# A change to a kernel

A Trainium2 kernel in Tile. Each change is traced through the code before it is run; then its result is given, and at the end why.

## The inputs

From the reference program:

~~~python
D_MODEL = 1024
BATCH = 1
SEQ = 1024
DEPTH = 2
GRID_W = 64
CTX_LEN = 256
BRANCH = 256
MIX_WIDTH = 4 * BRANCH
CONV_K = 3
ATT_HEADS = 4
ATT_KV_HEADS = 2
HEAD_DIM = 64
ROPE_THETA = 10000.0
Q_BLOCK = 128
HG_HEADS = 4
HG_DK = BRANCH // HG_HEADS
HG_DV = BRANCH // HG_HEADS
HG_CHUNK = 64
FN_GROUPS = 4
FN_DIM = BRANCH // FN_GROUPS
EPS = 1e-6
IN_SPLITS = (256, 256, 256, 256,
             256, 128, 128, 256,
             256, 256, 256, 256, 256,
             256, 256)
IN_COLS = 3584
DEPTH_2 = 1
N_ATTN_HEADS = 16
QK_NOPE_DIM = 64
QK_ROPE_DIM = 32
V_HEAD_DIM = 64
Q_LORA_RANK = 384
KV_LORA_RANK = 256
ATTN_SCALE = (QK_NOPE_DIM + QK_ROPE_DIM) ** -0.5
N_SSD_HEADS = 16
SSD_HEAD_DIM = 64
SSD_GROUPS = 2
HEADS_PER_GROUP = N_SSD_HEADS // SSD_GROUPS
SSD_STATE = 128
SSD_CONV = 5
SSD_CHUNK = 128
D_INNER = N_SSD_HEADS * SSD_HEAD_DIM
GN = SSD_GROUPS * SSD_STATE
XBC_WIDTH = D_INNER + 2 * GN
ATTN_WIDTH = N_ATTN_HEADS * V_HEAD_DIM
D_FF = 2816
FFN_CONV = 3
def setup_inputs(seed=0):
    out = dict(first_inputs(seed))
    for name, value in second_inputs(seed + 1).items():
        if name != "x":
            out[name + "_2"] = value
    return out
def setup_inputs(seed=0):
    import zlib
    import numpy as np
    out = dict(_drawn_inputs(seed))
    spreads = {}
    factors = {'ctx': 8.0,
     'c_ctx': 6.066,
     'q_norm_g': 8.0,
     'k_norm_g': 8.0,
     'hgrn_lb': 5.538,
     'hgrn_norm_g': 3.657,
     'ctx_2': 3.024,
     'q_norm_2': 8.0,
     'ssd_conv_b_2': 5.704,
     'ssd_d_2': 7.409,
     'ffn_conv_b_2': 8.0}
    for name, (base, spread) in spreads.items():
        noise = np.random.default_rng([zlib.crc32(name.encode()), seed]).standard_normal(out[name].shape)
        drawn = base * np.exp(spread * noise) if base else spread * noise
        out[name] = __import__('jax').numpy.asarray(drawn.astype(out[name].dtype))
    for name, factor in factors.items():
        out[name] = (out[name] * factor).astype(out[name].dtype)
    return out
~~~

## The kernel

This version passes the check below. Parts that the changes do not touch are left out, as marked.

~~~python
from contextlib import ExitStack
from itertools import chain, cycle
import numpy as np
import concourse.bacc as bacc
import concourse.bass as bass
import concourse.tile as tile
from concourse import mybir
from concourse.bass_utils import run_bass_kernel_spmd
F32 = mybir.dt.float32
F32R = mybir.dt.float32r
I32 = mybir.dt.int32
U32 = mybir.dt.uint32
# ... lines 13 to 17 left out
P = 128
T = 1024
TC = 256
TA = T + TC
D = 1024
EPS = 1e-6
LAT = ((0, 512), (512, 512))
CTX = ((T, TC),)
ALL = LAT + CTX
HG_LEVELS = (1, 2, 4, 8, 16, 32, 64)
WTILE = 512
# ... lines 29 to 33 left out
IN2_TILES = ("cq0 cq1 cq2 ckv0 ckv1 kd0 B0 B1 C0 C1 xs0 xs1 xs2 xs3 xs4 xs5 xs6 xs7 z0 z1 z2 z3 z4 z5 z6 z7").split()
VEC = {}
def _vec_layout():
    at = 0
    for name, n in (("norm_g", 16), ("b_mod", 48), ("conv_w", 12), ("q_norm_g", 2), ("k_norm_g", 2), ("hgrn_lb", 8),
                    ("hgrn_norm_g", 4), ("final_g", 8), ("act", 32), ("b_mod_2", 48), ("mix_pre", 8), ("mix_post", 8),
# ... lines 40 to 46 left out
def f32(t):
    return t.bitcast(F32)
EB, EH, EL, LOG, TAIL, MX, LAG = 3, 3, 3, (), 2, 4, 1
NP = 2
MM = 0.213
GD, GX, HW, FO_WAIT = 0.4, 2, 5, 1.5
# ... lines 53 to 58 stand in the diff
ENG_L = lambda k: (k.V,)
SW = 8.0, 0.4, 1.2, 1.5, 2.0
HG_WAIT = 14.0, 1.0, 3.0, 2.0, 2.0, 3.0
class Kern:
    def __init__(self, tc, ctx):
        self.tc = tc
        self.nc = nc = tc.nc
        self.V, self.G, self.S, self.PE = nc.vector, nc.gpsimd, nc.scalar, nc.tensor
        self.const = ctx.enter_context(tc.tile_pool(name="const", bufs=1))
        self.tp = ctx.enter_context(tc.tile_pool(name="tp", bufs=2))
        self.dram = ctx.enter_context(tc.tile_pool(name="dr", bufs=1, space=DRAM))
        self.ps = ctx.enter_context(tc.tile_pool(name="ps", bufs=2, space=PSUM))
        self.flip = 0
        self.pending = None
        self.filler = iter(())
        self.calls = 0
        self.lane, self.owed = iter(()), 0.0
    def vec(self, name, i=0, n=None):
        a, m = VEC[name]
        return self.vecs[:, a + i:a + i + (m if n is None else n)]
    def setup(self, io):
        V, G, S = self.V, self.G, self.S
# ... lines 81 to 90 left out
        S.activation(act.rearrange("p a k -> p (a k)"), self.vec("act"), AF.Silu)
        self.act = []
        for b in range(2):
            t = self.const.tile([P, 8, 4], F32R, name=f"act{b}")
            for s in range(2):
                a = act[:, 2 * b + s, :].rearrange("p (k o) -> p k o", o=1)
                S.activation(t[:, :, s:s + 1], a, AF.Copy)
                V.tensor_tensor(t[:, :, 2 + s:3 + s], a, f32(t)[:, :, s:s + 1], op=ALU.subtract)
            self.act.append(t)
        self.qg = self.const.tile([P, 2], F32, name="qg")
        V.tensor_scalar(self.qg, self.vec("q_norm_g"), 0.125, None, op0=ALU.mult)
        a = VEC["ssd_conv_w"][0]
        self.ssd_half = self.const.tile([P, 72], F32, name="ssd_half")
# ... lines 104 to 110 stand in the diff
        self.nc.sync.dma_start(out=out, in_=in_)
    def psum(self, tag="mm", shape=(P, 512), bufs=None):
        bufs = bufs or {"mm": 3, "t": 3, "o": 2}[tag]
        return self.ps.tile(list(shape), F32, tag=tag, name=tag, bufs=bufs)
    def tmp(self, tag, shape=(P, 512), dt=F32, bufs=2):
        bufs = {"sp": 3, "acc": 1}.get(tag, bufs)
        return self.tp.tile(list(shape), dt, tag=tag, name=tag, bufs=bufs)
    def ctmp(self, pool, tag, shape, bufs):
        return pool.tile(list(shape), F32, tag=tag, name=tag, bufs=bufs)
    def xtile(self, pool, n, name):
        if n == TC:
            return pool.tile([P, TC], F32R, tag="xc", name=name, bufs=16)
        return pool.tile([P, 512], F32R, tag="xb", name=name, bufs=32)
    def held(self, pool, tag, n):
        return pool.tile([P, n], F32, tag=f"{tag}_{n}", name=tag, bufs=1 if n == TC else 2)
    def evac(self, out, in_, scale=None):
        self.flip ^= 1
        if self.flip:
            self.S.activation(out, in_, AF.Copy, scale=1.0 if scale is None else scale)
        elif scale is None:
            self.V.tensor_copy(out, in_)
        else:
            self.V.tensor_scalar(out, in_, scale, None, op0=ALU.mult)
    def fill(self, n):
        self.calls += 1
        return next(self.filler, 0.0) if n and self.calls % n == 0 else 0.0
# ... lines 137 to 143 stand in the diff
            self.owed = 0.0
    def weights(self, ap, n, width=P, subs=None, raws=None):
        out = []
        for a in range(0, n, WTILE):
            m = min(WTILE, n - a)
            raw = (raws or self.wp).tile([P, WTILE], F32, tag="wr", name="wr", bufs=14 if raws else 3)[:, :m]
            hi = self.wp.tile([P, WTILE], F32R, tag="wh", name="wh", bufs=6)[:, :m]
            lo = self.wp.tile([P, WTILE], F32R, tag="wl", name="wl", bufs=6)[:, :m]
            self.load(raw, ap[:, a:a + m])
            self.S.activation(hi, raw, AF.Copy)
            (next(subs) if subs else self.G).tensor_tensor(lo, raw, f32(hi), op=ALU.subtract)
            out += [(hi[:, k:k + width], lo[:, k:k + width]) for k in range(0, m, width)]
# ... lines 156 to 162 left out
    def rsqrt(self, v, n, tag="rs"):
        V = self.V
        i = self.tmp(tag + "i", (P, 32), I32)
# ... lines 166 to 168 left out
        for it in range(3):
            t = self.tmp(tag + "t", (P, 32))
            V.tensor_tensor(t[:, :n], y, y, op=ALU.mult)
            V.scalar_tensor_tensor(t[:, :n], t[:, :n], -0.5, v, op0=ALU.mult, op1=ALU.mult)
            z = self.tmp(tag + "y", (P, 32))
# ... lines 174 to 176 left out
    def rstd(self, sq, n, count, heads=1):
        s = self.psum("t")
        self.rstd_sum(s, sq, n, heads)
        return self.rstd_spread(self.rstd_root(s, n // P * heads, count), n, heads)
    def rstd_sum(self, s, sq, n, heads):
        ones = self.bd2 if heads == 2 else self.one
        for j in range(n // P):
            self.PE.matmul(s[:, j * heads:(j + 1) * heads], sq[:, j * P:(j + 1) * P], ones)
    def rstd_root(self, s, n, count):
        v = self.tmp("rsv", (P, 32))
        self.V.tensor_scalar(v[:, :n], s[:, :n], 1.0 / count, EPS, op0=ALU.mult, op1=ALU.add)
        return self.rsqrt(v[:, :n], n)
    def rstd_spread(self, r, n, heads):
        nt = n // P
        b = self.psum("t")
        if heads > 1:
            w = self.tmp("nt")
            self.V.tensor_scalar(w[:, :n].rearrange("p (h d) -> p h d", d=P // heads),
                                 r.rearrange("p (h o) -> p h o", o=1).to_broadcast([P, heads * nt, P // heads]),
                                 1.0, 0.0, op0=ALU.mult, op1=ALU.add)
        for j in range(nt):
            rj = w[:, j * P:(j + 1) * P] if heads > 1 else r[:, j:j + 1].to_broadcast([P, P])
            self.PE.transpose(b[:, j * P:(j + 1) * P], rj, self.ident)
        return b[:, :n]
    def split(self, hi, lo, x):
        self.S.activation(hi, x, AF.Copy)
        self.V.tensor_tensor(lo, x, f32(hi), op=ALU.subtract)
    def modulation(self, w, act, bias, tiles, out, subs=None, raws=None):
        V, PE = self.V, self.PE
        subs = subs or cycle((V,))
        for j in tiles:
            row = self.psum()[0:4]
            for c in range(4):
                parts = self.weights(w[j // 4, c], 1024, 512, subs, raws)
                for k in range(2):
                    for i in range(2):
                        PE.matmul(row, act[:, 2 * c + k, :], parts[k][i], start=c + k + i == 0, stop=c + k + i == 5)
            r = self.tmp("sp")[0:4]
            self.S.activation(r, row, AF.Copy)
            t = self.psum()
            for i in range(4):
                PE.transpose(t[:, 4 * i:4 * i + 4], r[:, i * P:(i + 1) * P], self.ident[0:4, 0:4])
            tv = t[:, :16].rearrange("p (i a) -> p i a", a=4)
            u = self.tmp("mu", (P, 4, 2))
            V.tensor_tensor(u, tv[:, :, 0:2],
                            bias[:, j:j + 4].rearrange("p (i o) -> p i o", o=1).to_broadcast([P, 4, 2]), op=ALU.add)
            V.tensor_tensor(out[:, j:j + 4], u, tv[:, :, 2:4], op=ALU.add)
            yield 24 * MM
    def gain(self, scale, g, name):
        out = self.const.tile([P, 8, 2], F32, name=name)
# ... lines 227 to 239 stand in the diff
    def norm_apply(self, tiles, n, r, gain, shift, hi, lo):
        for k, x in enumerate(tiles):
            t = self.tmp("nt")[:, :n]
            self.V.scalar_tensor_tensor(t, x, gain[k], r, op0=ALU.mult, op1=ALU.mult)
            if k in NA:
                self.S.activation(t, t, AF.Identity, bias=shift[k])
                self.S.activation(hi[k], t, AF.Copy)
                self.G.tensor_tensor(lo[k], t, f32(hi[k]), op=ALU.subtract)
            else:
                self.S.activation(hi[k], t, AF.Identity, bias=shift[k])
                self.V.scalar_tensor_tensor(lo[k], t, shift[k], f32(hi[k]), op0=ALU.add, op1=ALU.subtract)
# ... lines 251 to 256 stand in the diff
                for k in range(k_tiles):
                    i = 0
                    for a, b in ((wk[k][0], xh[k]), (wk[k][0], xl[k]), (wk[k][1], xh[k])):
                        self.PE.matmul(ps, a, b, start=k + i == 0, stop=k == k_tiles - 1 and i == 2)
                        i += 1
                    if k < k_tiles - 1:
                        yield 3 * MM * n / 512
                use(t0, n, ps)
                yield 3 * MM * n / 512
        yield self.fill(fill)
    def run_all(self, lane):
        for _ in lane:
            pass
    def silu2(self, out, x, t):
        self.S.activation(t, x, AF.Tanh, scale=0.5)
        self.V.scalar_tensor_tensor(out, t, 1.0, x, op0=ALU.add, op1=ALU.mult)
    def spill(self, dst):
        def use(t0, n, ps):
            t = self.tmp("sp")
            self.evac(t[:, :n], ps)
            self.store(dst[:, t0:t0 + n], t[:, :n])
        return use
    def hybrid_in(self, x, layer, w_in, need_ctx, names, out):
        names = names.split()
        while names:
            now = names[:2] if names[0] == "fu0" else names[:1]
            names = names[len(now):]
            blocks = ALL if need_ctx or now[0][:2] in ("k0", "v0", "ff", "fb", "hi") else LAT
            ts = [self.dram.tile([P, TA], F32, name=f"{name}_{layer}") for name in now]
# ... lines 286 to 292 stand in the diff
            us = (pool.tile([P, T + 2], F32, tag="cu", name="cu"), pool.tile([P, TC + 2], F32, tag="cux", name="cux"))
            for u, n in zip(us, (T, TC)):
                G.memset(u[:, 0:1], 0.0)
                G.memset(u[:, n + 1:n + 2], 0.0)
            w = self.vec("conv_w", (layer * 2 + i) * 3, 3)
            def part(t0):
                return us[t0 >= T], t0 % T
            def c_in(t0, n, ps):
                u, s0 = part(t0)
                self.evac(u[:, 1 + s0:1 + s0 + n], ps)
            def v_in(t0, n, ps):
                u, s0 = part(t0)
                V.tensor_tensor(u[:, 1 + s0:1 + s0 + n], u[:, 1 + s0:1 + s0 + n], ps, op=ALU.mult)
            def b_in(t0, n, ps):
                u, s0 = part(t0)
                c = self.tmp("sp")[:, :n]
                V.tensor_scalar(c, u[:, s0:s0 + n], w[:, 0:1], None, op0=ALU.mult)
                for a in (1, 2):
                    V.scalar_tensor_tensor(c, u[:, s0 + a:s0 + a + n], w[:, a:a + 1], c, op0=ALU.mult, op1=ALU.add)
                V.tensor_tensor(c, c, ps, op=ALU.mult)
                self.store(y[i][:, t0:t0 + n], c)
            for kind, use in (("cc", c_in), ("cv", v_in), ("cb", b_in)):
                yield from self.project([w_in[IN_TILES.index(f"{kind}{i}")]], x, 8, blocks, [use])
    def gqa_heads(self, pool, src, n, gain):
        V, S = self.V, self.S
        x = self.ctmp(pool, "qx", (P, TA), 1)
        self.load(x[:, :n], src[:, :n])
        sums = self.psum("t")
        self.dense(3.0)
        for t0, m in ALL:
            if t0 < n:
                q = self.tmp("sq")
                S.activation(q[:, :m], x[:, t0:t0 + m], AF.Square)
                self.dense(0.7)
                self.rstd_sum(sums[:, t0 // P * 2:], q[:, :m], m, 2)
        r = self.rstd_root(sums, n // P * 2, 64)
        self.dense(3.0)
        for t0, m in ALL:
            if t0 >= n:
                continue
            self.dense(1.0)
            b = self.rstd_spread(r[:, t0 // P * 2:(t0 + m) // P * 2], m, 2)
            V.scalar_tensor_tensor(x[:, t0:t0 + m], x[:, t0:t0 + m], gain, b, op0=ALU.mult, op1=ALU.mult)
            if t0 < T:
                rope = self.ctmp(pool, "rope", (P, 2, 512), 1)
# ... lines 338 to 345 left out
        V = self.V
# ... lines 347 to 353 left out
        V.tensor_reduce(r, m, axis=AX.X, op=ALU.min)
# ... lines 355 to 358 left out
    def weigh(self, pool, out, keys, n, scores, v, beside, pieces):
        V, G, S, PE = self.V, self.G, self.S, self.PE
        o = self.psum("o")[:, :n]
        es, waiting, sent = [], [], []
# ... lines 363 to 368 left out
        for i, j in enumerate(keys):
# ... lines 370 to 373 left out
            lo = pool.tile([P, 512], F32R, tag="el", name="el", bufs=EL)[:, :n]
# ... lines 375 to 379 left out
            waiting.append((v(j), hi, lo))
# ... lines 381 to 388 left out
        for _ in beside or ():
# ... lines 390 to 399 left out
        V, S, PE = self.V, self.S, self.PE
# ... lines 401 to 416 left out
        V, G, S = self.V, self.G, self.S
# ... lines 418 to 428 left out
        V, S = self.V, self.S
# ... lines 430 to 445 left out
        V, S = self.V, self.S
# ... lines 447 to 500 left out
    def hgrn_bounds(self):
        V, S = self.V, self.S
        l = self.vec("hgrn_lb", 0, 8).rearrange("p (d l c) -> p d l c", d=2, l=2)
        out = []
        for s in (1, 0):
            d = self.const.tile([P, 2, 2], F32, name=f"lbd{s}")
            V.tensor_tensor(d, l[:, :, s], l[:, :, 1 - s], op=ALU.subtract)
            e = self.const.tile([P, 2, 2], F32, name=f"lbe{s}")
            S.activation(e, d, AF.Abs)
            S.activation(e, e, AF.Exp, scale=-1.0)
            S.activation(e, e, AF.Ln, bias=1.0)
            V.tensor_scalar(d, d, 0.0, None, op0=ALU.min)
            V.tensor_tensor(d, d, e, op=ALU.subtract)
            out.append(d)
        self.log_lb, self.log_1mlb = out
        self.lb_diff = self.const.tile([P, 2, 2], F32, name="lbdiff")
        V.tensor_tensor(self.lb_diff, self.log_1mlb, self.log_lb, op=ALU.subtract)
    def hgrn_gates(self, pool, src, layer, d, c):
        V, S = self.V, self.S
# ... lines 520 to 525 left out
        V.scalar_tensor_tensor(lf, x, 0.0, e, op0=ALU.min, op1=ALU.subtract)
        V.tensor_tensor(k, lf, x, op=ALU.subtract)
# ... lines 528 to 535 left out
        V.tensor_tensor(lf, lf, e, op=ALU.add)
        return lf, k
    def hgrn(self, pool, layer, src, need_ctx, y):
        V, G, S, PE = self.V, self.G, self.S, self.PE
# ... lines 540 to 552 left out
        for c in range(2):
# ... lines 554 to 603 left out
            for t0, n in ALL if need_ctx else LAT:
                ts = slice(t0, t0 + n)
                self.hgrn_block(pool, layer, c, t0, n, src, vt[:, ts], state, mask, [a[:, ts] for a in cums],
                                [k[:, ts] for k in keys], y)
    def hgrn_block(self, pool, layer, c, t0, n, src, vt, state, mask, cum, key, y):
        V, G, S, PE = self.V, self.G, self.S, self.PE
# ... lines 610 to 615 left out
        acc = [self.ctmp(pool, "sc", (P, 512), 3)[:, :n] for _ in range(2)]
# ... lines 617 to 676 left out
        sq = temp()
        S.activation(sq, os_, AF.Square, scale=0.5)
# ... lines 679 to 686 left out
    def fourier(self, pool, src, t0, n, chan, alt, pos, y):
        V, G, S, PE = self.V, self.G, self.S, self.PE
# ... lines 689 to 703 left out
        nt = nh // P
        ah = [pool.tile([P, 2, 256], F32R, tag=f"fah{j}", name="fah") for j in range(nt)]
        al = [pool.tile([P, 2, 256], F32R, tag=f"fal{j}", name="fal") for j in range(nt)]
        for j in range(nt):
            s = self.psum("t")
            self.dense(0.5)
# ... lines 710 to 720 left out
        for c in range(2):
            cs = slice(c * P, (c + 1) * P)
            pq = [self.psum("o")[:, :nh] for _ in range(2)]
            for j in range(nt):
                raw = pool.tile([P, T], F32, tag="fr", name="fr", bufs=2)[:, :n]
                hi = pool.tile([P, T], F32R, tag="fph", name="fph", bufs=2)[:, :n]
                lo = pool.tile([P, T], F32R, tag="fpl", name="fpl", bufs=2)[:, :n]
                self.load(raw, pos[j])
                S.activation(hi, raw, AF.Copy)
                (V if j % 2 else G).tensor_tensor(lo, raw, f32(hi), op=ALU.subtract)
                self.dense(FO_WAIT)
                for part in range(2):
                    ks = slice(part * nh, (part + 1) * nh)
                    for i, (l, r) in enumerate(((ah, hi), (ah, lo), (al, hi))):
                        PE.matmul(pq[part], l[j][:, part, cs], r[:, ks], start=j == 0 and i == 0,
                                  stop=part == 1 and j == nt - 1 and i == 2)
            for m in (mh, ml):
                PE.matmul(pq[0], m[:, cs], alt_row[:, :nh], start=False, stop=m is ml)
            a2 = self.psum("t")
            for j in range(nt):
                for x in (ah, al):
                    PE.matmul(a2[:, 0:2], x[j][:, 0, cs], alt_col, start=j == 0 and x is ah, stop=False)
            for m in (mh, ml):
                PE.matmul(a2[:, 0:2], m[:, cs], one_row, start=False, stop=m is ml)
            w = pool.tile([P, T], F32, tag="fy", name="fy", bufs=2)
            sn = pool.tile([P, T // 2], F32, tag="fs", name="fs", bufs=2)
            S.activation(sn[:, :nh], pq[1], AF.Copy)
            V.tensor_tensor(w[:, 0:nh], pq[0], sn[:, :nh], op=ALU.subtract)
# ... lines 749 to 769 stand in the diff
        for m in range(8):
            def use(t0_, n_, ps):
                old = self.ctmp(pool, "old", (P, 512), 2)[:, :n]
# ... lines 773 to 797 stand in the diff
                self.load(chan, io["fchan"])
                alt = (fp.tile([1, 512], F32R, name="alt_row"), fp.tile([P, 2], F32R, name="alt_col"),
                       fp.tile([1, 2], F32R, name="one_row"))
                a = self.ctmp(fp, "fs", (P, T // 2), 2)
                self.load(a[0:1], io["alt"][0:1])
                self.S.activation(alt[0], a[0:1], AF.Copy)
                self.S.activation(alt[2], a[0:1, 0:1].to_broadcast([1, 2]), AF.Copy)
                a = self.ctmp(fp, "fs", (P, T // 2), 2)
                self.load(a[:, 0:2], io["altc"])
                self.S.activation(alt[1], a[:, 0:2], AF.Copy)
                self.fourier(fp, src, 0, T, chan, alt, [io["fdft"][j] for j in range(4)], y)
                if need_ctx:
                    chan2 = fp.tile([P, 2 * P], F32, name="chan2")
                    self.G.tensor_scalar(chan2, chan, 2.0, 0.0, op0=ALU.mult, op1=ALU.add)
                    self.fourier(fp, src, T, TC, chan2, alt, [io["fdftc"]], y)
            self.dense_to(src, "k0 v0 q0 q1")
            with pool_of("gqa") as gp:
                self.gqa(gp, layer, src, need_ctx, y)
            with pool_of("hg") as hp:
                self.hgrn(hp, layer, src, need_ctx, y)
            self.run_all(self.lane)
        close_x()
        return y, src
    def first_block(self, io):
        tc, V = self.tc, self.V
        def pool_x(name):
            ctx = ExitStack()
            return ctx.enter_context(tc.tile_pool(name=name, bufs=1, side="right", reuse_waits="tile")), ctx
        mod = [self.const.tile([P, 24, 2], F32, name=f"mod{l}") for l in range(2)]
        mod2 = self.const.tile([P, 48, 2], F32, name="mod2")
# ... lines 828 to 897 stand in the diff
        for name in names.split():
            kind = name.rstrip("0123456789")
            i = int(name[len(kind):])
            w = w_in[IN2_TILES.index(name)]
            if name not in out:
                out[name] = self.dram.tile([P, TA], F32, name=f"s2_{name}")
            if kind not in ("xs", "B", "C"):
                yield from self.project([w], x, 8, blocks, [self.spill(out[name])], 1)
                done[name] = True
                continue
            n_all = sum(n for _, n in blocks)
            first = blocks[0][0]
            u = self.cpool.tile([P, T + 4], F32, tag="cu", name="cu")
            G.memset(u[:, 0:2], 0.0)
            G.memset(u[:, n_all + 2:n_all + 4], 0.0)
            yield from self.project([w], x, 8, blocks,
                                    [lambda t0, n, ps: self.evac(u[:, 2 + t0 - first:2 + t0 - first + n], ps)], 1)
            j = {"xs": 0, "B": 8, "C": 10}[kind] + i
            cw, b = self.ssd_half[:, 5 * j:5 * j + 5], self.ssd_half[:, 60 + j:61 + j]
            for t0, n in blocks:
                s0 = t0 - first
                c = self.tmp("sp")[:, :n]
                E = next(engines)
                E.tensor_scalar(c, u[:, s0:s0 + n], cw[:, 0:1], b, op0=ALU.mult, op1=ALU.add)
                for a in range(1, 5):
                    E.scalar_tensor_tensor(c, u[:, s0 + a:s0 + a + n], cw[:, a:a + 1], c, op0=ALU.mult, op1=ALU.add)
                t = self.tmp("sp")[:, :n]
                S.activation(t, c, AF.Tanh)
                V.scalar_tensor_tensor(t, t, 1.0, c, op0=ALU.add, op1=ALU.mult)
                self.store(out[name][:, t0:t0 + n], t)
            done[name] = True
    def normed_store(self, temp, src, blocks, gain, out):
        for t0, n in blocks:
            ts = []
            for x in src:
                t = temp()[:, :n]
                self.load(t, x[:, t0:t0 + n])
                ts.append(t)
            self.dense(4.0)
            s = self.psum("t")
            self.rstd_sum(s, self.sumsq(ts, n), n, 1)
            r = self.rstd_root(s, n // P, len(src) * P)
            self.dense(4.0)
            r = self.rstd_spread(r, n, 1)
# ... lines 942 to 944 left out
    def parts(self, pool, src, blocks):
        out = {}
        for t0, n in blocks:
            hs, ls = [], []
            for k, x in enumerate(src):
                t = self.ctmp(pool, "np", (P, 512), 4)[:, :n]
                self.load(t, x[:, t0:t0 + n])
                hs.append(pool.tile([P, n], F32R, name=f"np{t0}_{k}"))
                ls.append(pool.tile([P, n], F32R, name=f"nq{t0}_{k}"))
# ... lines 954 to 956 left out
    def mla_queries(self, pool, src, w_q, nope, rope):
        V, G, S = self.V, self.G, self.S
# ... lines 959 to 961 left out
        for m in (0, 8, 1, 2, 3, 4, 5, 6, 7, 9, 10, 11):
            wk = self.weights(w_q[m], 384)
            for t0, n in LAT:
# ... lines 965 to 978 left out
                lo = pool.tile([P, 512], F32R, tag="rl", name="rl", bufs=2)
# ... lines 980 to 983 left out
        V, G, S = self.V, self.G, self.S
        x = self.parts(pool, src["ckv"], ALL)
        def halves(tag, n, bufs=1):
            return [[pool.tile([P, n], F32R, name=f"{tag}{x}{h}") for x in "hl"] for h in range(2)]
# ... lines 988 to 994 left out
        for t0, n in ALL:
# ... lines 996 to 1015 left out
    def mla(self, mk, start, queries, close_q, before_last, io, y):
        V, G, S, PE = self.V, self.G, self.S, self.PE
# ... lines 1018 to 1022 left out
        if True:
# ... lines 1024 to 1078 left out
            first = maxima(0, 0, *LAT[0])
# ... lines 1080 to 1083 left out
            with self.tc.tile_pool(name="mla", bufs=1, side="left", reuse_waits="tile") as pool:
# ... lines 1085 to 1102 left out
        V, G, S, PE = self.V, self.G, self.S, self.PE
# ... lines 1104 to 1116 left out
        for t0, n in CTX + LAT:
# ... lines 1118 to 1160 left out
    def ssd(self, pool, src, done, steps, g, sums, y):
        V, G, S, PE = self.V, self.G, self.S, self.PE
# ... lines 1163 to 1174 left out
        for t0, n in CTX + LAT[::-1]:
# ... lines 1176 to 1200 left out
        def step(d, c, first):
# ... lines 1202 to 1220 left out
        for half, (t0, n) in enumerate(LAT):
# ... lines 1222 to 1227 left out
            for p in range(4 * g, 4 * g + 4):
# ... lines 1229 to 1255 left out
                acc = None
                for d in range(2):
# ... lines 1258 to 1271 left out
                    if acc is None:
                        acc = e
# ... lines 1274 to 1295 left out
    def ssd_all(self, pool, io, src, done, r_ssd, y):
        V, G, S = self.V, self.G, self.S
# ... lines 1298 to 1311 left out
        sums = [r_ssd[:, t0:t0 + n] for t0, n in LAT]
# ... lines 1313 to 1321 left out
        for (t0, n), s in zip(LAT, sums):
            V.tensor_copy(r_ssd[:, t0:t0 + n], self.rstd(s, n, D))
    def mixer_parts(self, pool, y, r_ssd, t0, n, ks):
        V, G, S = self.V, self.G, self.S
# ... lines 1326 to 1338 left out
    def mixer_out(self, y, early, close, r_ssd, w_out, blocks, beside):
        with ExitStack() as ctx:
            xp = ctx.enter_context(self.tc.tile_pool(name="mo_x", bufs=1, side="left", reuse_waits="tile"))
# ... lines 1342 to 1358 left out
    def add_square(self, acc, x, first):
        q = acc if first else self.tmp("sq")[:, :x.shape[1]]
        self.S.activation(q, x, AF.Square)
        if not first:
            self.V.tensor_tensor(acc, acc, q, op=ALU.add)
    def mixer_end(self, x_old, block, gain):
        t0, n, x_new, raw, acc = block
        V, G = self.V, self.G
# ... lines 1367 to 1393 left out
        V, S = self.V, self.S
        t0 = 510 * half
# ... lines 1396 to 1409 left out
        for b0, n, x, _, r in blocks:
# ... lines 1411 to 1413 left out
    def feed_forward(self, xp, xs, blocks, w_up, w_down, pre_gain, shift, post_gain, out, more):
        V, G, S, PE = self.V, self.G, self.S, self.PE
        with ExitStack() as ctx:
            hp = ctx.enter_context(self.tc.tile_pool(name="ff_h", bufs=1, side="left", reuse_waits="tile"))
            for half in range(2):
                hs = []
                for m in range(22):
# ... lines 1421 to 1428 left out
                    gs = xp.tile([P, 516], F32, tag="gs", name="gs", bufs=2)
# ... lines 1430 to 1433 left out
                    w, b = self.vec("ffn_conv_w", 3 * m, 3), self.vec("ffn_conv_b", m, 1)
                    c = self.ctmp(xp, "fc", (P, 514), 3)[:, :512]
# ... lines 1436 to 1441 left out
                    lo = hp.tile([P, 512], F32R, tag="fh", name="fhl", bufs=44)
                    self.split(hi, lo, c)
                    hs.append((hi, lo))
                    next(more, None)
                if half == 0:
                    xs = self.ffn_in(xp, 1, blocks, pre_gain, shift)
                else:
                    res = [f32(xp.tile([P, 514], F32R, tag="fx", name="res", bufs=16))[:, :512] for _ in range(8)]
                fs = []
                acc = self.tmp("acc")
                for m in range(8):
# ... lines 1453 to 1456 left out
                    self.add_square(acc, f, m == 0)
                    fs.append(f)
                r = self.rstd(acc, 512, D)
                for m, f in enumerate(fs):
                    o = res[m] if half else self.tmp(("nt", "sp")[m % 2])
                    for p0, p1, x, _ in self.of_blocks(blocks, 512 * half, 512 * half + 512):
                        self.load(o[:, p0 - 512 * half:p1 - 512 * half], x[m * P:(m + 1) * P])
                    V.scalar_tensor_tensor(f, f, post_gain[:, m:m + 1], r, op0=ALU.mult, op1=ALU.mult)
                    (V if m % 2 or m == 6 else G).tensor_tensor(o, o, f, op=ALU.add)
                    self.store(out[m * P:(m + 1) * P, 512 * half:512 * half + 512], o)
    def weight_pool(self, bufs):
# ... lines 1468 to 1481 stand in the diff
            mq = ExitStack()
            nope = [self.dram.tile([P, T], F32, name=f"qn{p}") for p in range(8)]
            rope = [[self.dram.tile([P, T], F32, name=f"qr{p}{a}") for a in "hl"] for p in range(4)]
            def lane():
                with tc.tile_pool(name="conv2", bufs=1, side="left", reuse_waits="tile") as self.cpool:
                    yield from self.second_in(x, w_in, "kd0 B0 C0 xs0 xs1 xs2 xs3 z0 z1 z2 z3 cq0 cq1 cq2 ckv0 ckv1 "
                                              "B1 C1 xs4 xs5 xs6 xs7 z4 z5 z6 z7", LAT, src, done, ENG_L(self))
                xctx.close()
                qpool = mq.enter_context(tc.tile_pool(name="mq", bufs=1, side="right", reuse_waits="tile"))
                yield from self.mla_queries(qpool, src["cq"], io["w_q_up"], nope, rope)
            self.lane = lane()
# ... lines 1493 to 1495 left out
        def before_last():
            rx = self.rows.enter_context(tc.tile_pool(name="rx", bufs=1, side="right", reuse_waits="tile"))
            for t0, n in ((0, 640), (640, 384)):
                blocks.append((t0, n, self.dram.tile([D, n], F32, name=f"x2_{t0}"),
                               self.dram.tile([D, n], F32, name=f"raw_{t0}"), rx.tile([P, n], F32, name=f"r_x{t0}")))
            self.early = mo.enter_context(tc.tile_pool(name="mo_p", bufs=1, side="right", reuse_waits="tile"))
            early.extend(self.mixer_parts(self.early, y, r_ssd, 0, 640, MO_ORDER[:3]))
        with tc.tile_pool(name="mk", bufs=1, side="left", reuse_waits="tile") as pool:
            start = self.mla_start(pool, src)
            self.mla(pool, start, (nope, rope), mq.close, before_last, io, y)
        def gated(chunk, g, name):
            t = self.const.tile([P, 8], F32, name=name)
            V.tensor_tensor(t, mod[:, 8 * chunk:8 * chunk + 8, 0], g, op=ALU.mult)
            return t
        g2, g5 = gated(2, self.vec("mix_post"), "g2"), gated(5, self.vec("ffn_post"), "g5")
        pre = self.gain(mod[:, 32:40], self.vec("ffn_pre"), "gainf")[:, :, 0]
        shift = [mod[:, 24 + k, 0:1] for k in range(8)]
        xs = []
        with ExitStack() as ctx:
            def first():
                yield from self.mixer_end(x1, blocks[0], g2)
                self.xp = ctx.enter_context(tc.tile_pool(name="ff_x", bufs=1, side="right", reuse_waits="tile"))
                xs.extend(self.ffn_in(self.xp, 0, blocks, pre, shift))
            self.mixer_out(y, early, mo.close, r_ssd, io["w_out_2"], blocks, (iter(()), first()))
            self.feed_forward(self.xp, xs, blocks, io["w_up"], io["w_down"], pre, shift, g5, out,
                              self.mixer_end(x1, blocks[1], g2))
    def run(self, io, out):
        self.io = io
# ... lines 1524 to 1582 left out
def _pack_second(a):
# ... lines 1584 to 1589 left out
    tiles = []
# ... lines 1591 to 1612 left out
    o["w_in"] = np.stack([_tiles(a["w_in"][l], order) for l in range(2)])
    o["w_mod"] = np.stack([_rows(a["w_mod"][l]) for l in range(2)])
    o["w_out"] = np.stack([_tiles(a["w_out"][l]) for l in range(2)])
# ... lines 1616 to 1646 left out
    io = {n: nc.dram_tensor(n, x.shape, mybir.dt.from_np(x.dtype), kind="ExternalInput").ap()
          for n, x in arrays.items()}
# ... lines 1649 to 1653 left out
~~~

## The check

Each version is built for the chip and then run in the instruction-level simulator with its race detector on. The run must end, and the outputs must be finite and agree with the reference within bounds. A version can fail by a data race, a semaphore race, a deadlock, NaN or inf, wrong values, a read of memory that it has not written, or a refusal by the build. The simulator fills memory that was never written with NaN and refuses most reads of bytes that still belong to an earlier tile. Tile gives a tile its slot at its first write; tiles of one tag take their slots in the order in which the code first writes them, while other ready work may be reordered; a deadlock over slots is found when the kernel is built.

## Change 1, to the kernel above

~~~diff
--- before.py
+++ after.py
@@ -53,6 +53,7 @@
 TINY = 1e-37
 MLA_ROT, MLA_TOP = (slice(64, 96), slice(32, 64)), (slice(96, 97), slice(0, 1))
 NA = 1, 4, 6
+HO = 1, 3, 5, 7
 MO = 5, 36
 MO_ORDER = [8, 0, 9, 1, 10, 2, 11, 3, 12, 4, 13, 5, 14, 6, 15, 7]
 ENG_C = lambda k: (k.V,)
@@ -104,7 +105,6 @@
         V.tensor_scalar(self.ssd_half, self.vecs[:, a:a + 72], 0.5, None, op0=ALU.mult)
         self.hgrn_half = self.const.tile([P, 4], F32, name="hgrn_half")
         V.tensor_scalar(self.hgrn_half, self.vec("hgrn_norm_g"), 0.5, None, op0=ALU.mult)
-        self.hgrn_bounds()
     def load(self, out, in_):
         self.nc.sync.dma_start(out=out, in_=in_)
     def store(self, out, in_):
@@ -137,7 +137,11 @@
     def dense(self, us):
         self.owed += us
         while self.owed > 0:
-            self.owed -= next(self.lane, us)
+            step = next(self.lane, us)
+            if step is None:
+                self.owed = 0.0
+            else:
+                self.owed -= step
     def dense_to(self, out, names):
         while not all(x in out for x in names.split()):
             next(self.lane)
@@ -227,13 +231,13 @@
         gb = g.rearrange("p (j o) -> p j o", o=1).to_broadcast([P, 8, 2])
         self.V.scalar_tensor_tensor(out, scale, 1.0, gb, op0=ALU.add, op1=ALU.mult)
         return out
-    def sumsq(self, tiles, n):
+    def sumsq(self, tiles, n, engine=None):
         acc = self.tmp("acc")[:, :n]
         for i, x in enumerate(tiles):
             q = acc if i == 0 else self.tmp("sq")[:, :n]
             self.S.activation(q, x, AF.Square)
             if i:
-                self.V.tensor_tensor(acc, acc, q, op=ALU.add)
+                (engine or self.V).tensor_tensor(acc, acc, q, op=ALU.add)
         return acc
     def norm_mod(self, tiles, n, gain, shift, hi, lo):
         self.norm_apply(tiles, n, self.rstd(self.sumsq(tiles, n), n, D), gain, shift, hi, lo)
@@ -251,6 +255,8 @@
     def project(self, ws, x, k_tiles, blocks, uses, fill=2):
         wks = [self.weights(w, k_tiles * P) for w in ws]
         for t0, n in blocks:
+            while (t0, n) not in x:
+                yield None
             xh, xl = x[t0, n]
             for wk, use in zip(wks, uses):
                 ps = self.psum()[:, :n]
@@ -286,7 +292,10 @@
             yield from self.project([w_in[IN_TILES.index(name)] for name in now], x, 8, blocks,
                                     [self.spill(t) for t in ts])
             out.update(zip(now, ts))
-    def hybrid_conv(self, pool, x, layer, w_in, need_ctx, y):
+    def hybrid_conv(self, pool_of, x, layer, w_in, need_ctx, y):
+        with pool_of("conv", "right") as pool:
+            yield from self.hybrid_conv_in(pool, x, layer, w_in, need_ctx, y)
+    def hybrid_conv_in(self, pool, x, layer, w_in, need_ctx, y):
         V, G, S = self.V, self.G, self.S
         blocks = ALL if need_ctx else LAT
         for i in range(2):
@@ -749,21 +758,21 @@
             V.tensor_tensor(w[:, nh + 1:n][:, ::-1], pq[0][:, 1:nh], sn[:, 1:nh], op=ALU.add)
             V.tensor_copy(w[:, nh:nh + 1], a2[:, 0:1])
             self.store(y[6 + c][:, t0:t0 + n], w[:, :n])
-    def hybrid_out(self, pool, layer, y, src, w_out, h_old, gate, t0, n):
+    def hybrid_out(self, pool, layer, y, src, w_out, h_old, gate, t0, n, sums, beside):
         V, G, S = self.V, self.G, self.S
         s = int(t0 >= T)
         hs, ls = {}, {}
         for k in range(8):
             t = self.ctmp(pool, "yl", (P, 512), 2)[:, :n]
             self.load(t, y[k][:, t0:t0 + n])
-            z = self.ctmp(pool, "zl", (P, 512), 2)[:, :n]
+            z = self.tmp("nt")[:, :n]
             self.load(z, src[("cz", "az", "hz", "fz")[k // 2] + str(k % 2)][:, t0:t0 + n])
             S.activation(z, z, AF.Silu)
             V.tensor_tensor(t, t, z, op=ALU.mult)
             a = pool.tile([P, 512], F32R, tag="yb", name="yh", bufs=20)[:, :n]
             b = pool.tile([P, 512], F32R, tag="yb", name="yl", bufs=20)[:, :n]
             S.activation(a, t, AF.Copy)
-            G.tensor_tensor(b, t, f32(a), op=ALU.subtract)
+            (G if k in HO else V).tensor_tensor(b, t, f32(a), op=ALU.subtract)
             hs[k] = a
             ls[k] = b
         out = []
@@ -773,25 +782,35 @@
                 self.load(old, h_old[s][m * P:(m + 1) * P, t0 - s * T:t0 - s * T + n])
                 t = pool.tile([P, 512], F32, tag="h", name="h", bufs=10)[:, :n]
                 V.scalar_tensor_tensor(t, ps, gate[:, m, s:s + 1], old, op0=ALU.mult, op1=ALU.add)
+                self.add_square(sums, t, m == 0)
                 out.append(t)
             self.run_all(self.project([w_out[m]], {(t0, n): (hs, ls)}, 8, ((t0, n),), [use], 0))
+            next(beside, None)
+        self.run_all(beside)
         return out
-    def normed(self, xp, tiles, n, gain, shift):
-        hi = [self.xtile(xp, n, "xh")[:, :n] for _ in range(8)]
-        lo = [self.xtile(xp, n, "xl")[:, :n] for _ in range(8)]
-        self.norm_mod(tiles, n, gain, shift, hi, lo)
-        return hi, lo
-    def hybrid_mix(self, layer, io, x, need_ctx, close_x):
+    def normed(self, xp, tiles, sums, t0, n, gain, shift, x):
+        s = self.psum("t")
+        self.rstd_sum(s, sums, n, 1)
+        r = self.rstd_root(s, n // P, D)
+        yield 3.0
+        r = self.rstd_spread(r, n, 1)
+        hi, lo = [[self.xtile(xp, n, f"x{a}")[:, :n] for _ in range(8)] for a in "hl"]
+        self.norm_apply(tiles, n, r, gain, shift, hi, lo)
+        x[t0, n] = hi, lo
+        yield 10.0
+    def hybrid_mix(self, layer, io, x, need_ctx, inputs, close_x):
         def pool_of(name, side="left"):
             return self.tc.tile_pool(name=f"{name}{layer}", bufs=1, side=side, reuse_waits="tile")
         w = io["w_in"][layer]
         y = [self.dram.tile([P, TA], F32, name=f"y{layer}_{k}") for k in range(8)]
         src = {}
-        with pool_of("conv", "right") as pool:
+        if True:
             self.lane = chain(
                 self.hybrid_in(x, layer, w, need_ctx, "fu0 fu1 k0 v0 q0 q1 ff0 fb0 hi0 hq0 ff1 fb1 hi1 hq1", src),
-                self.hybrid_conv(pool, x, layer, w, need_ctx, y),
+                self.hybrid_conv(pool_of, x, layer, w, need_ctx, y),
                 self.hybrid_in(x, layer, w, need_ctx, "cz0 cz1 az0 az1 hz0 hz1 fz0 fz1", src))
+            for us in inputs:
+                self.dense(us)
             self.dense_to(src, "fu0 fu1")
             with pool_of("fo") as fp:
                 chan = fp.tile([P, 2 * P], F32, name="chan")
@@ -828,70 +847,94 @@
         h = (io["xT"], io["ctxT"])
         xp, xctx = pool_x("xp0")
         x = {}
-        with tc.tile_pool(name="start", bufs=6, side="left", reuse_waits="tile") as sp:
-            first = self.modulation(io["w_mod"][0], self.act[0], self.vec("b_mod", 0, 24), (8, 12, 0, 4), mod[0],
-                                    cycle((V, self.G, V)), sp)
-            tiles, sums = {}, {}
-            for t0, n in ALL:
+        def inputs():
+            with tc.tile_pool(name="start", bufs=6, side="left", reuse_waits="tile") as sp:
+                first = self.modulation(io["w_mod"][0], self.act[0], self.vec("b_mod", 0, 24), (8, 12, 0, 4), mod[0],
+                                        cycle((V, self.G)), sp)
+                def load(t0, n):
+                    s = int(t0 >= T)
+                    out = []
+                    for k in range(8):
+                        out.append(sp.tile([P, n], F32, name=f"h{t0}_{k}", bufs=1))
+                        self.load(out[-1], h[s][k * P:(k + 1) * P, t0 - s * T:t0 - s * T + n])
+                    return out
                 next(first)
-                s = int(t0 >= T)
-                tiles[t0] = []
-                for k in range(8):
-                    t = sp.tile([P, n], F32, name=f"h{t0}_{k}", bufs=1)
-                    self.load(t, h[s][k * P:(k + 1) * P, t0 - s * T:t0 - s * T + n])
-                    tiles[t0].append(t)
-                sums[t0] = sp.tile([P, n], F32, name=f"sums{t0}", bufs=1)
-                for k, t in enumerate(tiles[t0]):
-                    self.add_square(sums[t0], t, k == 0)
-            self.run_all(first)
-            gain = self.gain(mod[0][:, 8:16], self.vec("norm_g", 0, 8), "gain0")
-            for t0, n in ALL:
-                s = int(t0 >= T)
-                x[t0, n] = hi, lo = [[self.xtile(xp, n, f"x{a}")[:, :n] for _ in range(8)] for a in "hl"]
-                self.norm_apply(tiles[t0], n, self.rstd(sums[t0], n, D), [gain[:, k, s:s + 1] for k in range(8)],
-                                [mod[0][:, k, s:s + 1] for k in range(8)], hi, lo)
+                tiles = load(*LAT[0])
+                sums = self.sumsq(tiles, 512)
+                next(first)
+                r = self.rstd(sums, 512, D)
+                self.run_all(first)
+                gain = self.gain(mod[0][:, 8:16], self.vec("norm_g", 0, 8), "gain0")
+                for t0, n in ALL:
+                    s = int(t0 >= T)
+                    if t0:
+                        tiles = load(t0, n)
+                        sums = self.sumsq(tiles, n)
+                        yield 5.0
+                    yield from self.normed(xp, tiles, sums, t0, n, [gain[:, k, s:s + 1] for k in range(8)],
+                                           [mod[0][:, k, s:s + 1] for k in range(8)], x)
         self.filler = chain(
             self.modulation(io["w_mod"][0], self.act[0], self.vec("b_mod", 0, 24), (16, 20), mod[0]),
             self.modulation(io["w_mod"][1], self.act[0], self.vec("b_mod", 24, 24), range(0, 24, 4), mod[1]),
             self.modulation(io["w_mod_2"], self.act[1], self.vec("b_mod_2"), range(0, 48, 4), mod2))
-        y, src = self.hybrid_mix(0, io, x, True, xctx.close)
+        y, src = self.hybrid_mix(0, io, x, True, inputs(), xctx.close)
         xp, xctx = pool_x("xp1")
         x = {}
         h1 = (self.dram.tile([D, T], F32, name="h1"),)
-        gain = self.gain(mod[1][:, 8:16], self.vec("norm_g", 8, 8), "gain1")
-        with tc.tile_pool(name="out0", bufs=1, side="left", reuse_waits="tile") as pool:
-            for t0, n in ALL:
-                s = int(t0 >= T)
-                ts = self.hybrid_out(pool, 0, y, src, io["w_out"][0], h, mod[0][:, 16:24], t0, n)
-                if s == 0:
-                    for m, t in enumerate(ts):
-                        self.store(h1[0][m * P:(m + 1) * P, t0:t0 + n], t)
-                x[t0, n] = self.normed(xp, ts, n, [gain[:, k, s:s + 1] for k in range(8)],
-                                       [mod[1][:, k, s:s + 1] for k in range(8)])
-        y, src = self.hybrid_mix(1, io, x, False, xctx.close)
+        gain1 = self.gain(mod[1][:, 8:16], self.vec("norm_g", 8, 8), "gain1")
+        def inputs1(y, src, xp, x):
+            with tc.tile_pool(name="out0", bufs=1, side="left", reuse_waits="tile") as pool:
+                more = iter(())
+                for t0, n in ALL:
+                    s = int(t0 >= T)
+                    sums = self.tmp("acc")[:, :n]
+                    ts = self.hybrid_out(pool, 0, y, src, io["w_out"][0], h, mod[0][:, 16:24], t0, n, sums, more)
+                    if s == 0:
+                        for m, t in enumerate(ts):
+                            self.store(h1[0][m * P:(m + 1) * P, t0:t0 + n], t)
+                    more = self.normed(xp, ts, sums, t0, n, [gain1[:, k, s:s + 1] for k in range(8)],
+                                       [mod[1][:, k, s:s + 1] for k in range(8)], x)
+                yield 5.0
+                yield from more
+        self.hgrn_bounds()
+        y, src = self.hybrid_mix(1, io, x, False, inputs1(y, src, xp, x), xctx.close)
         self.rp = self.rows.enter_context(tc.tile_pool(name="rows", bufs=1, side="right", reuse_waits="tile"))
         xp, xctx = pool_x("xp2")
         cp, cctx = pool_x("xp2c")
         x = {}
         gain = self.gain(mod2[:, 8:16], self.vec("mix_pre"), "gain2")
         x1 = self.dram.tile([D, T], F32, name="x1")
-        with tc.tile_pool(name="out1", bufs=1, side="left", reuse_waits="tile") as pool:
-            ts = []
-            for k in range(8):
-                t = pool.tile([P, 512], F32, tag="h", name="h", bufs=10)[:, :TC]
-                self.load(t, io["ctx2T"][k * P:(k + 1) * P])
-                ts.append(t)
-            x[T, TC] = self.normed(cp, ts, TC, [gain[:, k, 1:2] for k in range(8)],
-                                   [mod2[:, k, 1:2] for k in range(8)])
-            for t0, n in LAT:
-                ts = self.hybrid_out(pool, 1, y, src, io["w_out"][1], h1, mod[1][:, 16:24], t0, n)
-                r = self.rstd(self.sumsq(ts, n), n, D)
-                for k, t in enumerate(ts):
-                    V.scalar_tensor_tensor(t, t, self.vec("final_g", k, 1), r, op0=ALU.mult, op1=ALU.mult)
-                    self.store(x1[k * P:(k + 1) * P, t0:t0 + n], t)
-                x[t0, n] = self.normed(xp, ts, n, [gain[:, k, 0:1] for k in range(8)],
-                                       [mod2[:, k, 0:1] for k in range(8)])
-        return x, x1, mod2, xctx, cctx
+        def normed2(pool, ts, sums, t0, n):
+            s = self.psum("t")
+            self.rstd_sum(s, sums, n, 1)
+            r = self.rstd_root(s, n // P, D)
+            yield 3.0
+            r = self.rstd_spread(r, n, 1)
+            sums = self.tmp("acc")[:, :n]
+            for k, t in enumerate(ts):
+                V.scalar_tensor_tensor(t, t, self.vec("final_g", k, 1), r, op0=ALU.mult, op1=ALU.mult)
+                self.store(x1[k * P:(k + 1) * P, t0:t0 + n], t)
+                self.add_square(sums, t, k == 0)
+            yield 10.0
+            yield from self.normed(xp, ts, sums, t0, n, [gain[:, k, 0:1] for k in range(8)],
+                                   [mod2[:, k, 0:1] for k in range(8)], x)
+        def inputs2(y, src):
+            with tc.tile_pool(name="out1", bufs=1, side="left", reuse_waits="tile") as pool:
+                ts = []
+                for k in range(8):
+                    t = pool.tile([P, 512], F32, tag="h", name="h", bufs=10)[:, :TC]
+                    self.load(t, io["ctx2T"][k * P:(k + 1) * P])
+                    ts.append(t)
+                self.run_all(self.normed(cp, ts, self.sumsq(ts, TC), T, TC, [gain[:, k, 1:2] for k in range(8)],
+                                         [mod2[:, k, 1:2] for k in range(8)], x))
+                more = iter(())
+                for t0, n in LAT:
+                    sums = self.tmp("acc")[:, :n]
+                    ts = self.hybrid_out(pool, 1, y, src, io["w_out"][1], h1, mod[1][:, 16:24], t0, n, sums, more)
+                    more = normed2(pool, ts, sums, t0, n)
+                yield 5.0
+                yield from more
+        return x, x1, mod2, inputs2(y, src), xctx, cctx
     def second_in(self, x, w_in, names, blocks, out, done, engines):
         V, G, S = self.V, self.G, self.S
         engines = cycle(engines)
@@ -1468,14 +1511,18 @@
         ctx = ExitStack()
         self.wp = ctx.enter_context(self.tc.tile_pool(name="wp", bufs=bufs, side="left", reuse_waits="tile"))
         return ctx
-    def second_block(self, io, x, x1, mod, xctx, cctx, out):
+    def second_block(self, io, x, x1, mod, inputs, xctx, cctx, out):
         tc, V, G, S = self.tc, self.V, self.G, self.S
         src = {}
         w_in = io["w_in_2"]
         y = [self.dram.tile([P, T], F32, name=f"y2_{k}") for k in range(16)]
         r_ssd = self.rp.tile([P, T], F32, name="r_ssd")
-        with tc.tile_pool(name="conv2c", bufs=1, side="left", reuse_waits="tile") as self.cpool:
-            self.run_all(self.second_in(x, w_in, "kd0 B0 B1 xs0 xs1 xs2 xs3 xs4 xs5 xs6 xs7 ckv0 ckv1", CTX, src, {}, ENG_C(self)))
+        with tc.tile_pool(name="conv2c", bufs=1, side="right", reuse_waits="tile") as self.cpool:
+            self.lane = self.second_in(x, w_in, "kd0 B0 B1 xs0 xs1 xs2 xs3 xs4 xs5 xs6 xs7 ckv0 ckv1", CTX, src, {},
+                                       ENG_C(self))
+            for us in inputs:
+                self.dense(us)
+            self.run_all(self.lane)
         cctx.close()
         with tc.tile_pool(name="ssd", bufs=1, side="left", reuse_waits="tile") as pool:
             done = {}
~~~

### Trace

1. The hunks in order.
 - `HO` is a new tuple. `hgrn_bounds()` moves from setup to a point between the two layers.
 - `dense` accepts `None` from the lane, and `project` yields `None` while `(t0, n) not in x`.
 - `sumsq` gains an optional `engine`.
 - `hybrid_conv` opens its own "conv" pool on the right side, inside the lane.
 - `hybrid_out` takes `z` from tag "nt", splits `b` on G or V by `HO`, accumulates squares into `sums`, and advances `beside` once per `m`.
 - `normed` becomes a generator that fills `x[t0, n]`.
 - `hybrid_mix` is driven by `inputs`.
 - `first_block` becomes three generators, `inputs`, `inputs1` and `inputs2`. `normed2` takes tag "acc" twice.
 - `second_block` runs the context lane from `inputs`, with "conv2c" on the right side.

2. `dense` and `project`. With `step is None`, `self.owed = 0.0` ends the loop, so an unavailable block cannot spin there. Can `dense_to` or `run_all` spin on `None`? Each follows `for us in inputs`, which exhausts the generator. By then every `(t0, n)` key has been set by `x[t0, n] = hi, lo`. Both loops therefore make progress.

3. `HO`. `(G if k in HO else V).tensor_tensor(b, t, f32(a), ...)` has SBUF operands only, so either engine may run it. The Square into `sums` is a ScalarE read and write of SBUF, and the add is on VectorE. Both are legal.

4. `hgrn_bounds` moved. It now runs after the layer 0 `hybrid_mix` and before layer 1. Whether layer 0's gates read `log_lb` lies in lines 520 to 525 and 528 to 535, which are left out; nothing is concluded from that.

5. Pools. "conv" and "conv2c" are opened on the right after `xp` and closed before `close_x()` and `cctx.close()`, so the right side closes in stack order. "out0" and "out1" are left-side pools that close when their generators end, before "fo" and "ssd" are opened on the left. The call of `second_block` is left out, but the returned tuple and the new parameter list have the same order.

6. `inputs`. `tiles` and `sums` for the first block precede the end of the modulation. The gain is taken after `run_all(first)`. The "acc" tile of one block is read by `rstd` or by `normed`'s `rstd_sum` before the next `sumsq` writes another. With one "acc" slot this order is serial and clear.

7. `inputs1`, tag "acc". `tmp` holds `{"sp": 3, "acc": 1}`, so there is one slot. Call block 0's sums A0 and block 1's A1. A1 is first written at m=0 of block 1 by `self.add_square(sums, t, m == 0)`. Only afterwards does `next(beside, None)` emit `rstd_sum(s, sums, ...)`, which reads A0. Does that lock? A1's Square waits for A0's release, and the matmul reading A0 needs A0, the constants and a "t" PSUM slot, none of which depends on A1. Ready work may be reordered, so the matmul goes first and A0 is freed. The suspicion closes.

8. `inputs1`, tag "h" with `bufs=10`. Block 0 holds 8 slots. Block 1's m=0 and m=1 take slots 9 and 10. The second advance, after m=1, emits `norm_apply` over block 0's tiles. At m=2 the eleventh tile waits for block 0's first tile, whose last reader needs only A0's reciprocal root. That reader has been emitted and does not wait for A1, so it proceeds. The context block repeats the pattern.

9. `inputs2`, same counts. The 8 context tiles of tag "h" are consumed fully by `run_all(self.normed(cp, ...))`, so their slots come free. Block 0 of `LAT` runs with an empty `more`, writes 8 "h" tiles and A0. Then `more = normed2(...)`, which has a longer chain than `normed`.

10. Block 1 of `LAT`, trip by trip.
 - m=0: the ninth "h" tile; A1 is first written (after A0 is read, as in step 7). Advance 1 emits `rstd_sum` on A0 and the root.
 - m=1: the tenth "h" tile; A1 accumulates. Advance 2 emits `rstd_spread`, then `sums = self.tmp("acc")[:, :n]`, here called B0, with the scaling by `final_g`, the stores and `self.add_square(sums, t, k == 0)`.
 - m=2: the eleventh "h" tile. Advance 3 enters `normed`: `rstd_sum` on B0, root.
 - m=3: the twelfth "h" tile. Advance 4 emits the spread and `norm_apply` on block 0's tiles.

11. Who owns the single "acc" slot? First writes come in code order A0, A1, B0. B0's first write therefore waits for A1's release. A1's accessors are the `add_square` calls for m=0 to m=7 of block 1, and the `rstd_sum` of block 1's own `normed2`, which runs at `yield from more` after all eight trips.

12. Can A1 finish without B0? Its add at m=2 reads `t`, the eleventh "h" tile, written by `V.scalar_tensor_tensor(t, ps, gate..., old, ...)`. All 10 slots are then held: 8 by block 0, 2 by block 1's m=0 and m=1. Those two are read again by block 1's `normed2`, so they stay. A block 0 slot is freed only after its last reader, `norm_apply`'s `scalar_tensor_tensor(t, x, gain[k], r, ...)`. That `r` comes from `rstd_sum` on B0.

13. The circle closes: B0 waits for A1's slot; A1 waits for block 1's m=2 tile; that tile waits for a block 0 "h" slot; the slot waits for `norm_apply`, which waits for B0. Could reordering break it? It cannot put B0 before A1 in the same tag, and every other edge is a data or slot dependence. Could "acc" have two slots? `tmp` overrides `bufs` through `.get(tag, bufs)` with 1, and the diff leaves it so. With two blocks in `LAT`, block 1 always reaches this state.

14. Remaining places, briefly. `z` in tag "nt" has 2 slots with a short life inside one `k`; its reader is the multiply directly after. `conv2c`'s lane merely waits on `x` keys through `None`. Space cannot be totalled from the printed lines, though "zl" goes away.

15. Weighing. Steps 10 to 13 give a cycle over the "acc" and "h" slots that holds on every schedule, and such a cycle is found when the kernel is built, before any value is computed. The unseen lines 520 to 525 and 528 to 535 are only a possibility. The forecast is a deadlock in `inputs2`.

Verdict before the run: it deadlocks (chance of passing: 4 in 100).

### Result

The version deadlocked.

~~~text
DeadlockException: Deadlock detected!
Tile cu_17407 (needed by I-17408, InstMemset from kernel.py::954) is waiting for a slot of tag 'cu' (without tag= or offset=, a tile's tag is its name) of pool 'conv2c' (bufs=1); all of that tag's slots are held by cu_17330.
Tile acc_16904 (needed by I-16907, InstActivation from kernel.py::1404) is waiting for a slot of tag 'acc' (without tag= or offset=, a tile's tag is its name) of pool 'tp' (bufs=1); all of that tag's slots are held by acc_16707.
Tile old_17149 (needed by I-17150, InstDMACopy from kernel.py::109) is waiting for a slot of tag 'old' (without tag= or offset=, a tile's tag is its name) of pool 'out1' (bufs=2); all of that tag's slots are held by old_16980, old_17049.
Tile sq_16920 (needed by I-16921, InstActivation from kernel.py::1404) is waiting for a slot of tag 'sq' (without tag= or offset=, a tile's tag is its name) of pool 'tp' (bufs=2); all of that tag's slots are held by sq_16910, sq_16915.
Tile h_16982 (needed by I-16983, InstTensorScalarPtr from kernel.py::784) is waiting for a slot of tag 'h' (without tag= or offset=, a tile's tag is its name) of pool 'out1' (bufs=10); all of that tag's slots are held by h_16396, h_16438, h_16482, h_16526, h_16570, h_16614, h_16658, h_16702, h_16827, h_16894.
Tile mm_17168 (needed by I-17169, InstMatmult from kernel.py::266) is waiting for a slot of tag 'mm' (without tag= or offset=, a tile's tag is its name) of pool 'ps' (bufs=3); all of that tag's slots are held by mm_16955, mm_17024, mm_17124.
Tile wh_17290 (needed by I-17293, InstActivation from kernel.py::157) is waiting for a slot of tag 'wh' (without tag= or offset=, a tile's tag is its name) of pool 'wp' (bufs=6); all of that tag's slots are held by wh_17157, wh_17163, wh_17201, wh_17207, wh_17245, wh_17251.
[cut]
~~~

## Why change 1 failed

Another version passed the same check. Against the failing version (the hunks that bear on the fault; 3 others are left out):

~~~diff
--- before.py
+++ after.py
@@ -782,12 +782,14 @@
                 self.load(old, h_old[s][m * P:(m + 1) * P, t0 - s * T:t0 - s * T + n])
                 t = pool.tile([P, 512], F32, tag="h", name="h", bufs=10)[:, :n]
                 V.scalar_tensor_tensor(t, ps, gate[:, m, s:s + 1], old, op0=ALU.mult, op1=ALU.add)
-                self.add_square(sums, t, m == 0)
                 out.append(t)
             self.run_all(self.project([w_out[m]], {(t0, n): (hs, ls)}, 8, ((t0, n),), [use], 0))
             next(beside, None)
+            if m == 0:
+                sums = self.tmp("acc")[:, :n]
+            self.add_square(sums, out[m], m == 0)
         self.run_all(beside)
-        return out
+        return out, sums
     def normed(self, xp, tiles, sums, t0, n, gain, shift, x):
         s = self.psum("t")
         self.rstd_sum(s, sums, n, 1)
@@ -910,7 +911,7 @@
             r = self.rstd_root(s, n // P, D)
             yield 3.0
             r = self.rstd_spread(r, n, 1)
-            sums = self.tmp("acc")[:, :n]
+            sums = self.tmp("sp")[:, :n]
             for k, t in enumerate(ts):
                 V.scalar_tensor_tensor(t, t, self.vec("final_g", k, 1), r, op0=ALU.mult, op1=ALU.mult)
                 self.store(x1[k * P:(k + 1) * P, t0:t0 + n], t)
~~~

In `inputs2`, tag "acc" has one slot. Block 1 of `LAT` writes its sums there at m=0 (`acc_16707`) and keeps writing them until m=7. After m=1 `next(beside, None)` reaches `sums = self.tmp("acc")[:, :n]` in `normed2`, whose first write is `add_square`. That is `acc_16904`, waiting for `acc_16707`.

`acc_16707` still needs m=2, whose `h_16982` finds the 10 "h" slots held: eight numbered `h_16396` to `h_16702` (block 0), plus `h_16827` and `h_16894` (m=0 and m=1). A block 0 slot is freed only after `norm_apply`, whose root is taken from `acc_16904`. The cycle closes.

The lines "old", "mm", "wh" and "cu" likely follow from it. The two held "sq" tiles fit squares of block 0 whose adds wait for `acc_16904`.

The deciding rule, that tiles of one tag take slots in the order in which the code first writes them, comes from the check's description. The counts come from code and message.

The repair takes block 0's second sums from "sp" (3 slots), which removes the wait: a cure. Moving `add_square` after `next(beside, None)` puts the old sums' `rstd_sum` before the new first write. On its own it would leave this cycle (not run).

On a chip. The build stops while the instructions are being ordered, so no program exists and nothing reaches a chip.

The trace in hindsight. The forecast was right, and by the real cause. Steps 10 to 13 decided it: recounted, 8 + 2 = 10 "h" slots, one "acc" slot, and the second sums tile first written in the advance after m=1, as the tile numbers show.

Step 2 is false at "Each follows `for us in inputs`": `self.run_all(self.project([w_out[m]], {(t0, n): (hs, ls)}, ...` runs inside that loop, and is closed by its own dict, which holds the key.

Step 7 is settled by the message: `acc_16707` did get the slot, so the earlier sums had been released. Step 4 rested on left-out lines and concluded nothing; no printed hunk of the passing version moves `hgrn_bounds()` back (3 hunks are left out), and the message does not name it.

Step 1 is false at "`normed2` takes tag "acc" twice": its body takes the tag once. The two "acc" tiles of a block are the one from the loop of `inputs2` and the one from `normed2`, as steps 10 and 11 count them. Step 14 is loose on the lane of "conv2c": its only block is the context one, and `x[T, TC]` is set by the `run_all` in `inputs2` before the first `yield`, so that lane never yields `None`.

To carry over. When work on one block is interleaved with the next through a generator, list every tile of a one-slot tag in first-write order, and check that the holder can finish without a slot that the later tile's readers must free.
